# A change to a kernel

A Trainium2 kernel in Tile. Each change is traced through the code before it is run; then its result is given, and at the end why.

## The inputs

From the reference program:

~~~python
D_MODEL = 1024
BATCH = 1
SEQ = 512
DEPTH = 1
GLA_HEADS = 4
GLA_DK = D_MODEL // (2 * GLA_HEADS)
GLA_DV = D_MODEL // GLA_HEADS
GLA_GATE_RANK = 16
GLA_GATE_NORM = 16.0
GLA_CHUNK = 64
MLA_HEADS = 8
MLA_Q_RANK = 3 * D_MODEL // 8
MLA_KV_RANK = D_MODEL // 4
MLA_NOPE = D_MODEL // 16
MLA_ROPE = D_MODEL // 32
MLA_V = D_MODEL // MLA_HEADS
MLA_QBLOCK = 128
ROPE_THETA = 10000.0
D_FF = 4 * D_MODEL
EPS = 1e-6
POS_OFFSET_MAX = 1024
GLA_QK_W = GLA_HEADS * GLA_DK
GLA_V_W = GLA_HEADS * GLA_DV
MLA_QK_HEAD = MLA_NOPE + MLA_ROPE
SPLITS = (GLA_QK_W, GLA_QK_W, GLA_V_W, GLA_V_W, GLA_GATE_RANK, GLA_GATE_RANK,
          MLA_Q_RANK, MLA_KV_RANK, MLA_ROPE, D_MODEL, D_MODEL)
D_IN = sum(SPLITS)
SPLIT_IDX = tuple(int(i) for i in np.cumsum(SPLITS)[:-1])
kernel_name = 'hybrid_gla_mla_sqrelu_block'
_drawn_inputs = setup_inputs
def setup_inputs(seed: int = 0) -> dict:
    key = jax.random.key(seed)
    ks = jax.random.split(key, 24)
    f32 = jnp.float32
    L = DEPTH
    nrm = lambda k, shape, fan: jax.random.normal(k, shape, f32) * (fan ** -0.5)
    gain = lambda k, shape: 1.0 + 0.02 * jax.random.normal(k, shape, f32)
    x = jax.random.normal(ks[0], (BATCH, SEQ, D_MODEL), f32)
    positions = (jnp.arange(SEQ, dtype=jnp.int32)[None, :]
                 + jax.random.randint(ks[1], (BATCH, 1), 0, POS_OFFSET_MAX, dtype=jnp.int32))
    return {
        'x': x,
        'positions': positions,
        'g_mix': gain(ks[2], (L, D_MODEL)),
        'w_in': nrm(ks[3], (L, D_MODEL, D_IN), D_MODEL),
        'w_gate_f': nrm(ks[4], (L, GLA_GATE_RANK, GLA_QK_W), GLA_GATE_RANK),
        'b_gate_f': 0.1 * jax.random.normal(ks[5], (L, GLA_QK_W), f32),
        'w_gate_b': nrm(ks[6], (L, GLA_GATE_RANK, GLA_QK_W), GLA_GATE_RANK),
        'b_gate_b': 0.1 * jax.random.normal(ks[7], (L, GLA_QK_W), f32),
        'g_gla': gain(ks[8], (L, GLA_V_W)),
        'g_q': gain(ks[9], (L, MLA_Q_RANK)),
        'w_uq': nrm(ks[10], (L, MLA_Q_RANK, MLA_HEADS * MLA_QK_HEAD), MLA_Q_RANK),
        'g_kv': gain(ks[11], (L, MLA_KV_RANK)),
        'w_ukv': nrm(ks[12], (L, MLA_KV_RANK, MLA_HEADS * (MLA_NOPE + MLA_V)), MLA_KV_RANK),
        'w_out': nrm(ks[13], (L, D_MODEL, D_MODEL), D_MODEL),
        'g_mlp': gain(ks[14], (L, D_MODEL)),
        'w_ff1': nrm(ks[15], (L, D_MODEL, D_FF), D_MODEL),
        'w_ff2': nrm(ks[16], (L, D_FF, D_MODEL), D_FF),
        'g_final': gain(ks[17], (D_MODEL,)),
    }
def setup_inputs(seed=0):
    import zlib
    import numpy as np
    out = dict(_drawn_inputs(seed))
    spreads = {}
    factors = {'g_mix': 3.978,
     'b_gate_f': 5.384,
     'b_gate_b': 5.509,
     'g_gla': 8.0,
     'g_q': 8.0,
     'g_kv': 8.0,
     'g_mlp': 3.284,
     'g_final': 2.864}
    for name, (base, spread) in spreads.items():
        noise = np.random.default_rng([zlib.crc32(name.encode()), seed]).standard_normal(out[name].shape)
        drawn = base * np.exp(spread * noise) if base else spread * noise
        out[name] = __import__('jax').numpy.asarray(drawn.astype(out[name].dtype))
    for name, factor in factors.items():
        out[name] = (out[name] * factor).astype(out[name].dtype)
    return out
~~~

## The kernel

This version passes the check below. Parts that the changes do not touch are left out, as marked.

~~~python
from contextlib import ExitStack
import numpy as np
import concourse.bacc as bacc
import concourse.bass as bass
import concourse.tile as tile
from concourse import bass_utils, mybir
from concourse._compat import with_exitstack
from concourse.masks import make_identity
F32 = mybir.dt.float32
F32R = mybir.dt.float32r
I32 = mybir.dt.int32
AF = mybir.ActivationFunctionType
ALU = mybir.AluOpType
AX = mybir.AxisListType
P = 128
S = 512
NT = S // P
D = 1024
KD = D // P
DFF = 4096
EPS = 1e-6
GH, GDV = 4, 256
MH, NOPE, ROPE, MV = 8, 64, 32, 128
HALF = ROPE // 2
QK_SCALE = float((NOPE + ROPE) ** -0.5)
GQ_SCALE = float(P ** -0.5)
INV_NORM = 1.0 / 16.0
C_GQ, C_GK, C_GV, C_GR = 0, 512, 1024, 2048
C_ZG = 3072
C_CQ, C_CKV, C_KR = 3104, 3488, 3744
C_ZA, C_ZB = 3776, 4800
# ... lines 32 to 34 left out
INV_TWO_PI = float(1.0 / (2.0 * np.pi))
ROUND_MAGIC = 12582912.0
K_INV, K_SIGN = 0, 1
def shape_constants():
    c = np.zeros((P, 2), np.float32)
    p = np.arange(P)
    inv = np.power(np.float32(10000.0), -(np.arange(HALF, dtype=np.float32) / np.float32(HALF)))
    c[:, K_INV] = inv[p % HALF]
    c[:, K_SIGN] = np.where(p % ROPE < HALF, -1.0, 1.0)
    return c
@with_exitstack
def tile_block(ctx: ExitStack, tc: tile.TileContext, t, out: bass.AP):
    nc = tc.nc
    sb = ctx.enter_context(tc.tile_pool(name="sb", bufs=1))
    pp = ctx.enter_context(tc.tile_pool(name="pp", bufs=4, space=bass.MemoryType.PSUM))
    serial = [0]
    def tl(shape, dt, tag, bufs, name):
# ... lines 52 to 58 stand in the diff
        return tl([P, n], dt, "sm", 24, name)
    def ps(tag, name):
        serial[0] += 1
        return pp.tile([P, S], F32, tag=tag, bufs=4, name=f"{name}_{serial[0]}")
    def one(shape, dt, name):
        return sb.tile(shape, dt, tag=name, bufs=1, name=name)
    def raw(x):
        return x.bitcast(F32)
    def mm3(acc, lh, ll, rh, rl, start, stop, onto=False):
        nc.tensor.matmul(acc, lh, rh, start=start, stop=False, skip_group_check=onto)
        nc.tensor.matmul(acc, lh, rl, start=False, stop=False, skip_group_check=onto)
        nc.tensor.matmul(acc, ll, rh, start=False, stop=stop, skip_group_check=onto)
    def split(hi, lo, src, rest=nc.vector):
        nc.scalar.activation(hi, src, AF.Copy)
        rest.tensor_tensor(lo, src, raw(hi), op=ALU.subtract)
    def split_scaled(hi, lo, src, scale):
        nc.scalar.activation(hi, src, AF.Copy, scale=scale)
        nc.vector.scalar_tensor_tensor(lo, src, scale, raw(hi), op0=ALU.mult, op1=ALU.subtract)
# ... lines 77 to 82 left out
    def traced():
        return len(nc.cur_bb.bb.instructions)
    def in_program_order(start, engines=None):
        prev = {}
        for ins in nc.cur_bb.bb.instructions[start:]:
            if engines is not None and ins.engine not in engines:
                continue
            before = prev.get(ins.engine)
            if before is not None:
                issued_after(ins, before)
            prev[ins.engine] = ins.name
    PE_ONLY = (mybir.EngineType.PE,)
    SPLITTERS = (mybir.EngineType.Activation, mybir.EngineType.DVE)
    def goes_behind(late, early, engines):
        ins = nc.cur_bb.bb.instructions
        for e in engines:
            a, b = [[i for i in ins[x:y] if i.engine == e] for x, y in (early, late)]
            if a and b:
                issued_after(b[0], a[-1].name)
    ident = one([P, P], F32, "ident")
    make_identity(nc, ident)
    after = one([P, P], F32, "after")
    nc.gpsimd.memset(after, 1.0)
    nc.gpsimd.affine_select(
        after, after, pattern=[[-1, P]], compare_op=ALU.is_gt, fill=0.0, base=0, channel_multiplier=1
# ... lines 108 to 114 left out
    mhalf = one([P, 1], F32, "mhalf")
    nc.gpsimd.memset(mhalf, -0.5)
    nc.scalar.preload_act_table_set("exp_and_others")
    V_GLA, V_Q, V_KV, V_MLP, V_BF, V_BB, V_MIX, V_CST = 0, 8, 11, 13, 21, 25, 29, 37
    gvec = one([P, 48], F32, "gvec")
    nc.scalar.dma_start(gvec[:, 0 : V_CST + 2], t["columns"])
    gmix, cst = gvec[:, V_MIX : V_MIX + 8], gvec[:, V_CST : V_CST + 2]
# ... lines 122 to 144 left out
    class Flipped:
        def __init__(self, gains, name):
            self.gains, self.name = gains, name
            self.out = [u4(f"{name}T{k}") for k in range(KD)]
            self.banks = {}
        def rows(self, i, xs):
            half = i // 2
            if half not in self.banks:
                self.banks[half] = [ps("mm", f"{self.name}b{half}{j}") for j in range(4)]
            for k in range(KD):
                at = (k // 4) * 256 + (i % 2) * P
# ... lines 156 to 158 left out
        def evacuate(self, half, ks=range(KD)):
            tok = slice(half * 256, half * 256 + 256)
            for k in ks:
                hl = self.out[k]
                src = self.banks[half][k % 4][:, (k // 4) * 256 : (k // 4) * 256 + 256]
                split_scaled(hl[:, 0, tok], hl[:, 1, tok], src, self.gains[:, k : k + 1])
    def stage(nk, nw, name):
        wf = tl([P, nk, nw], F32, "wf", 3, f"{name}f")
        return wf
    def halves(nk, nw, name):
        wh = tl([P, nk, nw], F32R, "wh", 4, f"{name}h")
        wl = tl([P, nk, nw], F32R, "wl", 4, f"{name}l")
        return wh, wl
    def weights(src, name):
        k, w = src.shape
        nk = k // P
        wf = stage(nk, w, name)
        nc.sync.dma_start(wf, src.rearrange("(k p) w -> p k w", p=P))
        wh, wl = halves(nk, w, name)
        split(wh, wl, wf)
        return wh, wl
    w_in = t["w_in"][0]
    def proj_begin(w, col, name, tag="mm"):
        wh, wl = weights(w[:, col : col + P], name)
        return wh, wl, ps(tag, name)
    def proj_run(begun, src, half=None, ks=range(KD)):
        wh, wl, acc = begun
        c = slice(0, S) if half is None else slice(half * 256, half * 256 + 256)
        for k in ks:
            mm3(acc[:, c], wh[:, k, :], wl[:, k, :], src[k][:, 0, c], src[k][:, 1, c], k == 0, k == KD - 1)
        return acc
    def proj_T(col, name):
        return proj_run(proj_begin(w_in, col, name), xT)
    r_x, r_x2 = one([P, NT], F32, "r_x"), one([P, NT], F32, "r_x2")
    R = one([P, S], F32, "R")
    def feature_rstd(sq, n, name, scaled=False):
        return rstd_diag(feature_sums(sq, name), n, name, scaled)
    def feature_sums(sq, name, tag="at"):
        tot = ps(tag, f"{name}ss")
        for j in range(NT):
            nc.tensor.matmul(tot[:, j : j + 1], sq[:, j * P : (j + 1) * P], ones[:, 0:1], start=True, stop=True)
        return tot
    def rstd_diag(tot, n, name, scaled):
        r = r_x if name == "x" else sm(f"{name}r")
        if scaled:
            nc.vector.scalar_tensor_tensor(r, tot[:, 0:NT], 1.0 / n, r_x2, op0=ALU.mult, op1=ALU.mult)
            nc.vector.tensor_scalar(r, r, EPS, None, op0=ALU.add)
        else:
            nc.vector.tensor_scalar(r, tot[:, 0:NT], 1.0 / n, EPS, op0=ALU.mult, op1=ALU.add)
        nc.gpsimd.tensor_tensor(r, r, mhalf.to_broadcast([P, NT]), op=ALU.pow)
        if scaled:
            nc.vector.tensor_tensor(r, r, r_x, op=ALU.mult)
        rh, rl = sm(f"{name}rh", dt=F32R), sm(f"{name}rl")
        nc.vector.tensor_copy(rh, r)
        nc.vector.tensor_tensor(rl, r, raw(rh), op=ALU.subtract)
        diag = u4(f"{name}dg", F32R, (P, 2, NT, P))
        for x, c in ((0, raw(rh)), (1, rl)):
            nc.vector.tensor_tensor(
                diag[:, x], ident.unsqueeze(1).to_broadcast([P, NT, P]),
                c.unsqueeze(2).to_broadcast([P, NT, P]), op=ALU.mult,
            )
        return diag
    def spread(diag, name, tag="at"):
        rs = ps(tag, f"{name}rs")
        for x in range(2):
            nc.tensor.matmul(
                rs, ones_r, diag[:, x].rearrange("p a b -> p (a b)"), start=x == 0, stop=x == 1
            )
        return rs
    xT = [u4(f"xT{k}") for k in range(KD)]
    xraw = [u2(f"x{k}") for k in range(KD)]
# ... lines 230 to 255 stand in the diff
        nc.scalar.activation(q, xraw[k], AF.Square)
        if before is not None:
            nc.vector.tensor_tensor(q, q, before, op=ALU.add)
        return q
    for k in range(KD):
        wh, wl = (vh[k // 2][x][:, k % 2, :] for x in range(2))
        if k == 0:
            nc.vector.tensor_copy(wh, vraw[k])
            split_scaled(xT[k][:, 0, :], xT[k][:, 1, :], xraw[k], gmix[:, k : k + 1])
            nc.vector.tensor_tensor(wl, vraw[k], raw(wh), op=ALU.subtract)
        else:
# ... lines 267 to 285 stand in the diff
        nc.vector.tensor_tensor(
            gates[d][64:128, :], wg_raw[d][64:128, :], raw(gates[d][64:128, :]), op=ALU.subtract
        )
    gla_gain = one([P, 8], F32, "gla_gain")
    nc.vector.tensor_scalar(gla_gain, gvec[:, V_GLA : V_GLA + 8], 0.5, None, op0=ALU.mult)
    kr, kswap = u2("kr"), u2("kswap")
    z4 = u2("z4", F32R)
    def z_chunk():
        wf = stage(KD, 64, "wz")
        w3 = w_in.rearrange("(k p) w -> p k w", p=P)
        nc.sync.dma_start(wf[:, :, 0:32], w3[:, :, C_ZG : C_ZG + 32])
        nc.sync.dma_start(wf[:, :, 32:64], w3[:, :, C_KR : C_KR + 32])
        w, _ = halves(KD, P, "wz")
        split(w[:, :, 0:64], w[:, :, 64:128], wf)
        acc = ps("at", "zk")
        for k in range(KD):
            for x in range(2):
                nc.tensor.matmul(
                    acc, w[:, k, :], xT[k][:, x, :], start=k == 0 and x == 0, stop=k == KD - 1 and x == 1
                )
        both = u2("zkl")
        nc.scalar.activation(both[0:64, :], acc[64:128, :], AF.Copy)
        nc.vector.tensor_tensor(both[0:64, :], acc[0:64, :], both[0:64, :], op=ALU.add)
        nc.vector.tensor_tensor(kr[0:64, :], both[0:64, :], R[0:64, :], op=ALU.mult)
        nc.scalar.activation(z4[0:32, :], kr[0:32, :], AF.Copy)
        nc.vector.tensor_tensor(z4[32:64, :], kr[0:32, :], raw(z4[0:32, :]), op=ALU.subtract)
        nc.vector.tensor_copy(z4[64:128, :], raw(z4[0:64, :]))
# ... lines 313 to 325 stand in the diff
            nc.vector.tensor_scalar(m, acc, bias, 0.0, op0=ALU.add, op1=ALU.min)
            ms.append(m)
        nc.scalar.activation(l, l, AF.Exp, scale=-1.0)
        nc.scalar.activation(l, l, AF.Ln, bias=1.0)
        return {d: decays(d, l[:, i], ms[i]) for i, d in enumerate(("f", "b"))}
    def decays(d, l, m):
        sign = 1.0 if d == "f" else -1.0
        rr = tl([P, NT, P + 1], F32, "rr", 2, f"rr{d}")
        nc.gpsimd.memset(rr[:, :, 0:1], 0.0)
        for j in range(NT):
            c = slice(j * P, (j + 1) * P)
            nc.vector.tensor_tensor_scan(rr[:, j, 1:], m[:, c], l[:, c], 0.0, ALU.add, ALU.subtract)
        dif = u2(f"dif{d}", F32, (P, NT, P))
        off = 1 if d == "f" else 0
        mid = rr[:, :, 64:65]
        nc.vector.tensor_tensor(
            dif, rr[:, :, off : off + P], mid.to_broadcast([P, NT, P]), op=ALU.subtract
        )
        ee = u4(f"ee{d}", F32, (P, 2, NT, P))
        nc.scalar.activation(ee[:, 0], dif, AF.Exp, scale=sign * INV_NORM)
        nc.scalar.activation(ee[:, 1], dif, AF.Exp, scale=-sign * INV_NORM)
        v3 = tl([P, 3, NT], F32, "v3", 4, f"v3{d}")
        nc.gpsimd.tensor_copy(v3[:, 0, :], rr[:, :, 64])
        nc.gpsimd.tensor_tensor(v3[:, 1, :], rr[:, :, P], rr[:, :, 64], op=ALU.subtract)
        nc.gpsimd.tensor_copy(v3[:, 2, :], rr[:, :, P])
# ... lines 351 to 367 stand in the diff
                    parts[d][0][:, x].rearrange("p a b -> p (a b)"), op=ALU.mult,
                )
        nxt = u4("qk2", F32, (P, 2, NT, P))
        far = u4("qk3", F32, (P, 2, NT, P))
        def times(dst, src, coef):
            nc.gpsimd.tensor_tensor(dst, src, coef.unsqueeze(2).to_broadcast([P, 2, P]), op=ALU.mult)
        cf = {}
        for d in ("f", "b"):
            e3 = parts[d][1]
            fq, fk = (e3[:, 0], e3[:, 1]) if d == "f" else (e3[:, 1], e3[:, 0])
            eT = e3[:, 2]
            odd, even = slice(1, 4, 2), slice(0, 4, 2)
            qs, ks = (odd, even) if d == "f" else (even, odd)
            times(nxt[:, 0, qs], near[d][:, 0, qs], fq[:, qs])
            times(nxt[:, 1, ks], near[d][:, 1, ks], fk[:, ks])
            c3 = tl([P, 2, NT], F32, "c3", 4, f"c3{d}")
            lo, hi = slice(0, 2), slice(2, 4)
            qs, ks = (hi, lo) if d == "f" else (lo, hi)
            if d == "f":
                nc.gpsimd.tensor_copy(c3[:, 0, 2:3], fq[:, 2:3])
                nc.gpsimd.tensor_tensor(c3[:, 0, 3:4], fq[:, 3:4], eT[:, 2:3], op=ALU.mult)
                nc.gpsimd.tensor_tensor(c3[:, 1, 0:1], fk[:, 0:1], eT[:, 1:2], op=ALU.mult)
                nc.gpsimd.tensor_copy(c3[:, 1, 1:2], fk[:, 1:2])
            else:
                nc.gpsimd.tensor_tensor(c3[:, 0, 0:1], fq[:, 0:1], eT[:, 1:2], op=ALU.mult)
                nc.gpsimd.tensor_copy(c3[:, 0, 1:2], fq[:, 1:2])
                nc.gpsimd.tensor_copy(c3[:, 1, 2:3], fk[:, 2:3])
                nc.gpsimd.tensor_tensor(c3[:, 1, 3:4], fk[:, 3:4], eT[:, 2:3], op=ALU.mult)
            times(far[:, 0, qs], near[d][:, 0, qs], c3[:, 0, qs])
            times(far[:, 1, ks], near[d][:, 1, ks], c3[:, 1, ks])
        return near, nxt, far
    def gla_scores(near, nxt, far):
        bd = ps("at", "bd")
        for j in range(NT):
            nc.tensor.matmul(
                bd[:, j * P : (j + 1) * P], near["b"][:, 1, j], near["b"][:, 0, j], start=True, stop=True
            )
        bds = u2("bds")
        nc.scalar.activation(bds, bd, AF.Copy)
        res = []
        for j in range(NT):
            sc = ps("at", f"sc{j}")
            dj = slice(j * P, (j + 1) * P)
            n = j + 1 if j % 2 == 0 else j - 1
            far_q = slice(2, 4) if j < 2 else slice(0, 2)
            far_c = slice(2 * P, 4 * P) if j < 2 else slice(0, 2 * P)
            nc.tensor.matmul(sc[:, dj], near["f"][:, 1, j], near["f"][:, 0, j], start=True, stop=True)
            nc.tensor.matmul(sc[:, n * P : (n + 1) * P], nxt[:, 1, j], nxt[:, 0, n], start=True, stop=True)
            nc.tensor.matmul(
                sc[:, far_c], far[:, 1, j], far[:, 0, far_q].rearrange("p a b -> p (a b)"),
                start=True, stop=True,
            )
            nc.vector.copy_predicated(sc[:, dj], after.bitcast(I32), bds[:, dj])
            hl = u4(f"sc{j}")
# ... lines 422 to 498 stand in the diff
            if j == 0:
                begun = proj_begin(w_in, col, f"{name}0")
                proj_run(begun, xT, None, range(KD // 2))
                yield
                acc = proj_run(begun, xT, None, range(KD // 2, KD))
            else:
                acc = proj_T(col + j * P, f"{name}{j}")
            c = u2(f"{name}c{j}")
            nc.scalar.activation(c, acc, AF.Copy, scale=gvec[:, gcol + j : gcol + j + 1])
            s = u2(f"{name}s{j}")
            nc.scalar.activation(s, acc, AF.Square)
            if sqs:
                nc.vector.tensor_tensor(s, s, sqs[-1], op=ALU.add)
            cs.append(c)
            sqs.append(s)
        yield
        diag = feature_rstd(sqs[-1], n * P, name, True)
        yield
        rs = spread(diag, name, "mm")
        res = []
        for j in range(n):
            nc.vector.tensor_tensor(cs[j], cs[j], rs, op=ALU.mult)
            hl = u4(f"{name}hl{j}")
# ... lines 522 to 527 left out
        acc = ps("mm", name)
# ... lines 529 to 551 left out
    def rotary_q():
        accs = []
        for x in range(2):
            wf = stage(3, P, f"wr{x}")
            lo = NOPE + x * HALF
# ... lines 557 to 563 left out
        res = []
        for x in range(2):
            a, b = u2(f"roa{x}"), u2(f"rob{x}")
            ta, tb = (cos, sin) if x == 0 else (sin, cos)
# ... lines 568 to 570 left out
            hl = u4(f"ro{x}")
# ... lines 572 to 574 left out
    def rotary_k():
# ... lines 576 to 581 left out
        res = []
# ... lines 583 to 592 left out
    def up_units(pr):
# ... lines 594 to 604 left out
        wh, wl = halves(2, 384, f"wk{pr}")
        src = wk.rearrange("p k (h e) -> p k h e", h=2)
# ... lines 607 to 611 left out
        for i in range(2):
            q = u4(f"q{pr}{i}")
            h = (2 * pr + i) * HALF
            for x in range(2):
                at = NOPE + x * HALF
# ... lines 617 to 629 left out
        for j in range(2):
            acc = ps("mm", f"uv{pr}{j}")
            for i in range(2):
                tok = slice((2 * j + i) * P, (2 * j + i + 1) * P)
# ... lines 634 to 636 left out
            hl = u4(f"v{pr}{j}", F32R, (P, 2, 2, 256))
# ... lines 638 to 643 left out
    def att_scores(head, qt):
        q, kb, _, _ = heads[head]
        tok = slice(qt * P, (qt + 1) * P)
        acc = ps("at", f"s{head}{qt}")
# ... lines 648 to 650 left out
        nc.vector.tensor_reduce(top, acc, axis=AX.X, op=ALU.max, negate=True)
        e = u2(f"e{head}{qt}")
        tot = sm("tot", 1)
        nc.scalar.activation(e, acc, AF.Exp, bias=top, accum_out=tot)
# ... lines 655 to 660 left out
    def att_flip(head, qt):
# ... lines 662 to 664 left out
        tp = ps("at", f"tp{head}{qt}")
        for k in range(NT):
            nc.tensor.transpose(tp[:, k * P : (k + 1) * P], e[:, k * P : (k + 1) * P], ident)
        hi, lo = pTs[head, qt // 2]
        c = slice((qt % 2) * P, (qt % 2 + 1) * P)
        split(hi[:, :, c], lo[:, :, c], tp.rearrange("p (k q) -> p k q", k=NT))
    def att_values(head, half):
        if half == 0:
            avs[head] = ps("mm", f"av{head}")
        acc = avs[head]
        hi, lo = pTs.pop((head, half))
        _, _, vs, c = heads[head]
        for k in range(NT):
            vt = vs[k // 2]
            mm3(acc[:, half * 256 : (half + 1) * 256], vt[:, 0, k % 2, c], vt[:, 1, k % 2, c],
                hi[:, k, :], lo[:, k, :], k == 0, k == NT - 1)
        if half == 1:
            y = g2[head]
# ... lines 683 to 701 stand in the diff
            next(ckv_steps)
            marks = [traced()]
            next(cq_steps)
# ... lines 705 to 761 stand in the diff
            att_scores(n // 4, n % 4)
        next(units, None)
        b = n - LAG_B
        if 0 <= b < 4 * MH:
# ... lines 766 to 772 stand in the diff
    for i in range(MH):
        hl = u4(f"mg{i}")
        split_scaled(hl[:, 0, :], hl[:, 1, :], merged[i], 0.5)
        merged[i] = hl
    hrow = []
    for i in range(NT):
        r = u4(f"h{i}", F32, (P, D))
        nc.scalar.dma_start(r, t["x"][0, i * P : (i + 1) * P, :])
        hrow.append(r)
    hparts = {}
    def rows_product(lhs, w, nk, name, first_done, done, flip):
        for c in range(2):
            accs = [ps(("mm", "at")[c], f"{name}{c}{i}") for i in range(NT)]
            def piece(i, k2, wh, wl):
                tok = slice(i * P, (i + 1) * P)
                for kk in range(2):
                    k = 2 * k2 + kk
                    mm3(accs[i], lhs[k][:, 0, tok], lhs[k][:, 1, tok], wh[:, kk, :], wl[:, kk, :],
                        k == 0, k == nk - 1)
            staggered = 2 if c == 1 else 0
            kept = []
# ... lines 794 to 807 left out
            def part(i, which):
                tok = slice(i * P, (i + 1) * P)
# ... lines 810 to 825 left out
        nc.vector.tensor_tensor(hc, acc, hc, op=ALU.add)
# ... lines 827 to 835 left out
    def normed(i):
        at = traced()
        m = ms_rows[i]
        square_half(hrow[i], 1, hparts[i], m)
        rs = row_rstd(hparts[i])
# ... lines 841 to 845 left out
    def flipped(i):
        fm.rows(i, ms_rows[i])
        if i % 2 == 1:
            at = traced()
# ... lines 850 to 852 left out
    NQ = 4
    FQ = DFF // P // NQ
    NP = FQ // 2
    HT = S // 2
# ... lines 857 to 867 left out
    def split_w2(x, name):
        res = []
# ... lines 870 to 874 left out
    def prep(m, qd):
# ... lines 876 to 878 left out
        if m == 2:
            res = split_w2(B21, f"b2_{qd}")
# ... lines 881 to 899 left out
        res = split_w2(B11, f"b4_{qd}")
# ... lines 901 to 926 left out
        g1 = u4(f"ga{qd}{p}")
# ... lines 928 to 938 left out
        lo, hi = slice(0, HT), slice(HT, S)
# ... lines 940 to 944 left out
    def block_product(m, left, right, accs, begin, rb, cols=slice(0, S), out_cols=slice(0, S)):
        tok = slice(rb * P, (rb + 1) * P)
        for p in range(NP):
            lh, ll = left[p][m]
# ... lines 949 to 965 left out
    def out_left(i):
        o, rs = ms_rows[i], hparts[i][:, 3:4]
        nc.vector.scalar_tensor_tensor(o[:, 0:S], hrow[i][:, 0:S], rs, gfin[:, 0:S], op0=ALU.mult, op1=ALU.mult)
    def out_store(i):
        o, rs = ms_rows[i], hparts[i][:, 3:4]
# ... lines 971 to 973 left out
    def last_rows(left, right4, right2, x_accs):
        begun = traced()
        for rb in range(2):
# ... lines 977 to 979 left out
        e_accs = [ps("mm", f"ge{rb}") for rb in range(2)]
        parts = e_accs[1], ps("at", "gend")
# ... lines 982 to 1000 left out
    early = [proj_begin(w1, j * P, f"f0{j}", "at") for j in range(2)]
# ... lines 1002 to 1012 left out
    for qd in range(NQ):
        last = qd == NQ - 1
        left, right = [], {}
# ... lines 1016 to 1021 left out
        right[5] = prep(5, qd)
# ... lines 1023 to 1025 left out
        xs_ = [ps("at", f"gx{qd}{rb}") for rb in range(2)]
        zs_ = [ps("at", f"gz{qd}{rb}") for rb in range(2)]
        for n, m in enumerate(ORDER):
# ... lines 1029 to 1032 left out
            if m == 2:
                accs, begin = [ps("mm", f"gw{qd}{rb}") for rb in range(2)], True
# ... lines 1035 to 1037 left out
            else:
                accs, begin = (zs_, m == 5) if m in (5, 3) else (xs_, m == 1)
            adding = traced()
            for rb in range(2):
                block_product(m, left, right[m], accs, begin, rb)
                upper, lower = rb, 2 + rb
                if m in (1, 2):
                    add_rows(upper, 0, accs[rb])
                elif m in (6, 3):
                    add_rows(upper, 1, accs[rb])
                elif m in (5, 7):
                    add_rows(lower, 1, accs[rb])
                if m == 4:
                    add_rows(lower, 0, accs[rb])
                if last and m in (3, 7):
                    out_first(upper if m == 3 else lower)
            if behind:
                added = traced()
# ... lines 1056 to 1062 stand in the diff
    }
    out = nc.dram_tensor("out_0", [1, S, D], F32, kind="ExternalOutput").ap()
    with tile.TileContext(nc) as tc:
        tile_block(tc, t, out)
    return nc
def kernel(**inputs):
# ... lines 1069 to 1074 stand in the diff
        nc, [{f"in_{n}": a for n, a in arrays.items()}], core_ids=[0]
    )
    return res.results[0]["out_0"]
~~~

## The check

Each version is built for the chip and then run in the instruction-level simulator with its race detector on. The run must end, and the outputs must be finite and agree with the reference within bounds. A version can fail by a data race, a semaphore race, a deadlock, NaN or inf, wrong values, a read of memory that it has not written, or a refusal by the build. The simulator fills memory that was never written with NaN and refuses most reads of bytes that still belong to an earlier tile. Tile gives a tile its slot at its first write; tiles of one tag take their slots in the order in which the code first writes them, while other ready work may be reordered; a deadlock over slots is found when the kernel is built.

## Change 1, to the kernel above

~~~diff
--- before.py
+++ after.py
@@ -52,7 +52,7 @@
         serial[0] += 1
         return sb.tile(shape, dt, tag=tag, bufs=bufs, name=f"{name}_{serial[0]}")
     def u2(name, dt=F32, shape=(P, S)):
-        return tl(list(shape), dt, "u2", 25, name)
+        return tl(list(shape), dt, "u2", 29, name)
     def u4(name, dt=F32R, shape=(P, 2, S)):
         return tl(list(shape), dt, "u4", 26, name)
     def sm(name, n=4, dt=F32):
@@ -230,26 +230,22 @@
     vraw = [u2(f"vw{k}") for k in range(KD)]
     for k in range(KD):
         nc.sync.dma_start(xraw[k], t["xt"][k * P : (k + 1) * P, :])
-        nc.sync.dma_start(vraw[k], w_in[k * P : (k + 1) * P, C_GV : C_GV + S])
+        nc.sync.dma_start(vraw[k], t["w_first"][k * P : (k + 1) * P, :])
     load_gates()
-    def v_tiles(pr):
-        return [u4(f"gv{pr}{i}") for i in range(NT)]
-    def v_evict(acc, hl, i):
-        split_scaled(hl[:, 0, :], hl[:, 1, :], acc, r_x[:, i : i + 1])
     fixed = traced()
     warm = ps("at", "warm")
     for _ in range(8):
         nc.tensor.matmul(warm[:, :P], ident, ident, start=True, stop=True)
-    v_accs = [ps("mm", f"gv0{i}") for i in range(NT)]
-    vh = [halves(2, S, f"gv0{k}") for k in range(KD // 2)]
+    f_accs = [ps("mm", f"first{i}") for i in range(NT)]
+    vh = [halves(2, S, f"first{k}") for k in range(KD // 2)]
     sq = None
-    def values_with(k):
+    def first_with(k):
         hi, lo = xT[k][:, 0, :], xT[k][:, 1, :]
         wh, wl = vh[k // 2][0][:, k % 2, :], vh[k // 2][1][:, k % 2, :]
-        for x, (a, b) in enumerate(((hi, wh), (hi, wl), (lo, wh))):
+        for x, (a, b) in enumerate(((wh, hi), (wl, hi), (wh, lo))):
             for i in range(NT):
                 nc.tensor.matmul(
-                    v_accs[i], a[:, i * P : (i + 1) * P], b, start=k == 0 and x == 0, stop=k == KD - 1 and x == 2
+                    f_accs[i], a[:, i * P : (i + 1) * P], b, start=k == 0 and x == 0, stop=k == KD - 1 and x == 2
                 )
     def add_square(k, before):
         q = u2(f"sq{k}")
@@ -267,19 +263,33 @@
             split_scaled(xT[k][:, 0, :], xT[k][:, 1, :], xraw[k], gmix[:, k : k + 1])
             split(wh, wl, vraw[k])
         if k < 6:
-            values_with(k)
+            first_with(k)
         if k:
             sq = add_square(k - 1, sq)
     sq = add_square(KD - 1, sq)
     x_tot = feature_sums(sq, "x")
-    values_with(6)
-    values_with(7)
+    first_with(6)
+    first_with(7)
     x_diag = rstd_diag(x_tot, D, "x", False)
     nc.vector.tensor_tensor(r_x2, r_x, r_x, op=ALU.mult)
     nc.scalar.activation(R, spread(x_diag, "x"), AF.Copy)
-    v = v_tiles(0)
-    for i in range(NT):
-        v_evict(v_accs[i], v[i], i)
+    r_half = one([P, NT], F32, "r_half")
+    nc.vector.tensor_scalar(r_half, r_x, 0.5, None, op0=ALU.mult)
+    def gated(acc, name):
+        z = u2(f"z{name}")
+        nc.vector.tensor_tensor(z, acc, R, op=ALU.mult)
+        th = u2(f"t{name}")
+        nc.scalar.activation(th, z, AF.Tanh, scale=0.5)
+        return z, th
+    def qk_normed(h, x, acc):
+        n = u2(f"{'gq' if x == 0 else 'gk'}n{h}")
+        if x == 0:
+            nc.vector.scalar_tensor_tensor(n, acc, GQ_SCALE, R, op0=ALU.mult, op1=ALU.mult)
+        else:
+            nc.vector.tensor_tensor(n, acc, R, op=ALU.mult)
+        return n
+    qk = {(0, x): qk_normed(0, x, f_accs[x]) for x in range(2)}
+    g2 = [gated(f_accs[2 + x], f"b{x}")[1] for x in range(2)]
     in_program_order(fixed)
     for d in ("f", "b"):
         nc.scalar.activation(gates[d], wg_raw[d], AF.Copy)
@@ -313,13 +323,13 @@
         for a, b in ((32, 48), (48, 32)):
             nc.sync.dma_start(kswap[a + 32 : a + 48, :], kr[b : b + HALF, :])
             nc.sync.dma_start(kr[a + 32 : a + 48, :], kr[a : a + HALF, :])
-    def gate_parts(h):
+    def gate_parts(h, tag="at"):
         l = u4("l", F32)
         ms = []
         for i, d in enumerate(("f", "b")):
             bcol = (V_BF if d == "f" else V_BB) + h
             bias = gvec[:, bcol : bcol + 1]
-            acc = ps("at", f"gate{d}")
+            acc = ps(tag, f"gate{d}")
             nc.tensor.matmul(acc, gates[d][:, h * P : (h + 1) * P], z4, start=True, stop=True)
             nc.scalar.activation(l[:, i], acc, AF.Abs, bias=bias)
             m = u2(f"m{d}")
@@ -351,17 +361,15 @@
         e3 = tl([P, 3, NT], F32, "e3", 4, f"e3{d}")
         nc.scalar.activation(e3, v3, AF.Exp, scale=INV_NORM)
         return ee, e3
+    def project_qk(h, x):
+        col, name = ((C_GQ, "gq"), (C_GK, "gk"))[x]
+        qk[h, x] = qk_normed(h, x, proj_T(col + h * P, f"{name}{h}"))
     def gla_qk(h, parts):
         near = {}
         for d in ("f", "b"):
             near[d] = u4(f"qk{d}", F32, (P, 2, NT, P))
-        for x, (col, name) in enumerate(((C_GQ, "gq"), (C_GK, "gk"))):
-            acc = proj_T(col + h * P, f"{name}{h}")
-            n = u2(f"{name}n{h}")
-            if x == 0:
-                nc.vector.scalar_tensor_tensor(n, acc, GQ_SCALE, R, op0=ALU.mult, op1=ALU.mult)
-            else:
-                nc.vector.tensor_tensor(n, acc, R, op=ALU.mult)
+        for x in range(2):
+            n = qk.pop((h, x))
             for d in ("f", "b"):
                 nc.vector.tensor_tensor(
                     near[d][:, x].rearrange("p a b -> p (a b)"), n,
@@ -422,77 +430,140 @@
             split(hl[:, 0, :], hl[:, 1, :], sc)
             res.append(hl)
         return res
-    def gla_v(pr):
-        accs = [ps("mm", f"gv{pr}{i}") for i in range(NT)]
-        col = C_GV + pr * S
-        res = v_tiles(pr)
-        def piece(i, k2, wh, wl):
-            tok = slice(i * P, (i + 1) * P)
-            for kk in range(2):
-                k = 2 * k2 + kk
-                mm3(accs[i], xT[k][:, 0, tok], xT[k][:, 1, tok], wh[:, kk, :], wl[:, kk, :], k == 0, k == KD - 1)
-        kept = []
-        for k2 in range(KD // 2):
-            wh, wl = weights(w_in[k2 * 2 * P : (k2 + 1) * 2 * P, col : col + S], f"gv{pr}{k2}")
-            if k2 >= 2:
-                kept.append((k2, wh, wl))
-                continue
-            for i in range(NT):
-                piece(i, k2, wh, wl)
-        for i in range(NT):
-            for k2, wh, wl in kept:
-                piece(i, k2, wh, wl)
-            v_evict(accs[i], res[i], i)
-        return res
-    def gated(acc, name):
-        z = u2(f"z{name}")
-        nc.vector.tensor_tensor(z, acc, R, op=ALU.mult)
-        th = u2(f"t{name}")
-        nc.scalar.activation(th, z, AF.Tanh, scale=0.5)
-        return z, th
-    def gla_g1(h, js=(0, 1)):
-        res = []
-        for j in js:
-            f = 2 * h + j
-            z, th = gated(proj_T(C_GR + f * P, f"gr{f}"), f"r{f}")
-            g1 = u2(f"g1{f}")
-            nc.vector.scalar_tensor_tensor(g1, th, 1.0, z, op0=ALU.add, op1=ALU.mult)
-            _, ta = gated(proj_T(C_ZA + f * P, f"za{f}"), f"a{f}")
-            nc.vector.scalar_tensor_tensor(g1, ta, 1.0, g1, op0=ALU.add, op1=ALU.mult)
-            res.append(g1)
-        return res
+    SEVEN = (1, 2, 5, 6, 3, 7, 4)
+    LO, HI = slice(0, 256), slice(256, S)
+    x_left = []
+    def x_sums():
+        for p in range(KD // 2):
+            a, b = xraw[p], xraw[p + KD // 2]
+            for u, k in ((a, p), (b, p + KD // 2)):
+                nc.scalar.activation(u, u, AF.Copy, scale=gmix[:, k : k + 1])
+            y, z = u2(f"xy{p}"), u2(f"xz{p}")
+            add = nc.gpsimd.tensor_tensor
+            add(y[:, LO], a[:, HI], b[:, HI], op=ALU.add)
+            add(y[:, HI], y[:, LO], a[:, LO], op=ALU.subtract)
+            add(z[:, LO], a[:, LO], a[:, HI], op=ALU.subtract)
+            add(z[:, HI], b[:, LO], y[:, HI], op=ALU.subtract)
+            sy, sz = u4(f"xsy{p}"), u4(f"xsz{p}")
+            split(sy[:, 0], sy[:, 1], y)
+            split(sz[:, 0], sz[:, 1], z)
+            upper, lower = xT[p], xT[p + KD // 2]
+            x_left.append({m: (src[:, 0, c], src[:, 1, c]) for m, src, c in (
+                (1, upper, LO), (2, lower, LO), (4, lower, HI), (5, sy, LO), (6, sy, HI), (7, sz, LO), (3, sz, HI),
+            )})
+    class Seven:
+        def __init__(self, col, name, sink):
+            self.col, self.name, self.sink = col, name, sink
+            self.blocks, self.right = [None] * 4, {}
+        def load(self, x):
+            self.blocks[x] = [u4(f"{self.name}w{x}{g}", F32, (P, 2, S)) for g in range(2)]
+            for g in range(2):
+                r = ((x // 2) * 4 + 2 * g) * P
+                c = self.col + (x % 2) * S
+                nc.sync.dma_start(
+                    self.blocks[x][g], w_in[r : r + 2 * P, c : c + S].rearrange("(k p) w -> p k w", p=P)
+                )
+        def less(self, dst, x, y):
+            for g in range(2):
+                nc.gpsimd.tensor_tensor(
+                    self.blocks[dst][g], self.blocks[x][g], self.blocks[y][g], op=ALU.subtract
+                )
+        def prepare(self, m):
+            x = {1: 0, 2: 2, 5: 0, 6: 0, 3: 3, 7: 1, 4: 2}[m]
+            if m == 5:
+                self.less(0, 1, 0)
+            elif m == 6:
+                self.less(0, 3, 0)
+            elif m == 3:
+                self.less(2, 2, 0)
+            elif m == 7:
+                self.less(1, 3, 1)
+            self.right[m] = []
+            for g in range(2):
+                wh, wl = halves(2, S, f"{self.name}{m}{g}")
+                split(wh, wl, self.blocks[x][g])
+                self.right[m].append((wh, wl))
+        def product(self, m):
+            if m == 1:
+                self.xs = [ps("at", f"{self.name}x{rb}") for rb in range(2)]
+                self.c11, self.c12, self.c22 = ([u2(f"{self.name}{c}") for _ in range(2)] for c in "abc")
+            elif m == 2:
+                self.ws = [ps("mm", f"{self.name}w{rb}") for rb in range(2)]
+            elif m == 5:
+                self.zs = [ps("at", f"{self.name}z{rb}") for rb in range(2)]
+            accs = {2: "ws", 5: "zs", 3: "zs"}.get(m, "xs")
+            accs = getattr(self, accs)
+            begin = m in (1, 2, 5)
+            right = self.right.pop(m)
+            for rb in range(2):
+                acc, tok = accs[rb], slice(rb * P, (rb + 1) * P)
+                for p in range(KD // 2):
+                    lh, ll = x_left[p][m]
+                    wh, wl = right[p // 2]
+                    mm3(acc, lh[:, tok], ll[:, tok], wh[:, p % 2, :], wl[:, p % 2, :],
+                        begin and p == 0, p == KD // 2 - 1, not begin)
+                if m in (1, 5, 6):
+                    c = {1: self.c11, 5: self.c22, 6: self.c12}[m][rb]
+                    nc.scalar.activation(c, acc, AF.Copy)
+                elif m == 4:
+                    self.sink(2 + rb, 0, acc, u2(f"{self.name}d"))
+                else:
+                    c = {2: self.c11, 3: self.c12, 7: self.c22}[m][rb]
+                    nc.vector.tensor_tensor(c, acc, c, op=ALU.add)
+                    self.sink(rb + (2 if m == 7 else 0), int(m != 2), c, c)
+    g1, v = {}, {}
+    def gr_rows(i, half, src, dst):
+        th = u2(f"tr{i}{half}")
+        nc.scalar.activation(th, src, AF.Tanh, scale=r_half[:, i : i + 1])
+        nc.vector.scalar_tensor_tensor(dst, th, 1.0, src, op0=ALU.add, op1=ALU.mult)
+        g1[i, half] = dst
+    def za_rows(i, half, src, dst):
+        nc.scalar.activation(dst, src, AF.Tanh, scale=r_half[:, i : i + 1])
+        g = g1[i, half]
+        nc.vector.scalar_tensor_tensor(g, dst, 1.0, g, op0=ALU.add, op1=ALU.mult)
+    def gv_rows(i, half, src, dst):
+        v[i, half] = u4(f"gv{half}{i}")
+        split_scaled(v[i, half][:, 0, :], v[i, half][:, 1, :], src, r_x[:, i : i + 1])
     def mla_g2(f):
         return gated(proj_T(C_ZB + f * P, f"zb{f}"), f"b{f}")[1]
-    def gla_out(h, sc, v, g1, name):
-        accs = [ps("at", f"{name}o{j}") for j in range(2)]
+    def gla_out(h, sc):
+        half, at = h // 2, (h % 2) * GDV
+        accs = [ps("at", f"gla{h}o{j}") for j in range(2)]
+        c = slice(at, at + GDV)
+        for i in range(NT):
+            o = accs[i // 2][:, (i % 2) * GDV : (i % 2 + 1) * GDV]
+            tok = slice(i * P, (i + 1) * P)
+            for j in range(NT):
+                mm3(o, sc[j][:, 0, tok], sc[j][:, 1, tok], v[j, half][:, 0, c], v[j, half][:, 1, c],
+                    j == 0, j == NT - 1)
+        tot = sm(f"gla{h}ss")
+        for i in range(NT):
+            o = accs[i // 2][:, (i % 2) * GDV : (i % 2 + 1) * GDV]
+            junk = u2(f"gla{h}sq")
+            nc.scalar.activation(junk[:, 0:GDV], o, AF.Square, accum_out=tot[:, i : i + 1])
+            g = g1[i, half][:, c]
+            nc.vector.tensor_tensor(g, o, g, op=ALU.mult)
+        nc.gpsimd.tensor_scalar(tot, tot, 1.0 / GDV, EPS, op0=ALU.mult, op1=ALU.add)
+        nc.gpsimd.tensor_tensor(tot, tot, mhalf.to_broadcast([P, NT]), op=ALU.pow)
+        nc.gpsimd.tensor_tensor(tot, tot, r_x, op=ALU.mult)
+        for i in range(NT):
+            g = g1[i, half][:, c]
+            nc.gpsimd.tensor_scalar(g, g, tot[:, i : i + 1], None, op0=ALU.mult)
+    def gla_turn(h, early=None):
+        half, at = h // 2, (h % 2) * GDV
+        began = traced()
         for dv in range(2):
-            for j in range(NT):
-                at = (h % 2) * GDV + dv * P
-                c = slice(at, at + P)
-                mm3(accs[dv], v[j][:, 0, c], v[j][:, 1, c], sc[j][:, 0, :], sc[j][:, 1, :],
-                    j == 0, j == NT - 1)
-        sq = []
-        for dv in range(2):
-            s = u2(f"{name}sq{dv}")
-            nc.scalar.activation(s, accs[dv], AF.Square)
-            sq.append(s)
             f = 2 * h + dv
-            nc.vector.scalar_tensor_tensor(
-                g1[dv], accs[dv], gla_gain[:, f : f + 1], g1[dv], op0=ALU.mult, op1=ALU.mult
-            )
-        nc.vector.tensor_tensor(sq[0], sq[0], sq[1], op=ALU.add)
-        return sq[0]
-    def gla_rstd(sq, g1, name, early):
-        at = traced()
-        tot = feature_sums(sq, name, "mm")
+            tp = ps("at", f"y1{f}")
+            for i in range(NT):
+                nc.tensor.transpose(
+                    tp[:, i * P : (i + 1) * P], g1[i, half][:, at + dv * P : at + (dv + 1) * P], ident
+                )
+            y = u2(f"y1{f}")
+            nc.scalar.activation(y, tp, AF.Copy, scale=gla_gain[:, f : f + 1])
+            y1.append(y)
         if early is not None:
-            goes_behind((at, traced()), early, PE_ONLY)
-        return rstd_diag(tot, GDV, name, False), g1, name
-    def gla_norm(diag, g1, name):
-        rs = spread(diag, name, "mm")
-        for dv in range(2):
-            nc.vector.tensor_tensor(g1[dv], g1[dv], rs, op=ALU.mult)
-        return g1
+            goes_behind((began, traced()), early, PE_ONLY)
     def latent(col, n, gcol, name):
         cs, sqs = [], []
         for j in range(n):
@@ -683,19 +754,41 @@
             nc.vector.scalar_tensor_tensor(y, y, 1.0, acc, op0=ALU.add, op1=ALU.mult)
             nc.gpsimd.tensor_tensor(y, y, y1[head], op=ALU.add)
             merged[head] = y
-    y1, g2 = [], []
+    y1 = []
+    def zb_gate(f):
+        g2.append(gated(proj_T(C_ZB + f * P, f"zb{f}"), f"b{f}")[1])
     z_chunk()
-    g1 = gla_g1(0, (0,))
-    parts = gate_parts(0)
-    g1 += gla_g1(0, (1,))
-    waiting = None
+    sevens = [Seven(C_GR, "gr", gr_rows), Seven(C_ZA, "za", za_rows), Seven(C_GV, "gv", gv_rows)]
+    for x in (0, 2, 1, 3):
+        sevens[0].load(x)
+    x_sums()
+    zb_gate(2)
+    steps = [(a, m) for a in range(3) for m in SEVEN]
+    ordered = traced()
+    for a, m in steps[:2]:
+        sevens[a].prepare(m)
+    for n, (a, m) in enumerate(steps):
+        if n + 2 < len(steps):
+            b, mm = steps[n + 2]
+            if a + 1 < 3:
+                for x in {3: (0,), 7: (2, 1), 4: (3,)}.get(m, ()):
+                    sevens[a + 1].load(x)
+            sevens[b].prepare(mm)
+        if m == 4 and a < 2:
+            zb_gate(3 + a)
+        if m == 4 and a == 2:
+            project_qk(1, 0)
+        sevens[a].product(m)
+        if a == 2 and m == 3:
+            parts = gate_parts(0, "mm")
+    in_program_order(ordered, PE_ONLY)
+    near, nxt, far = gla_qk(0, parts)
+    scored = None
     for h in range(GH):
         last = h == GH - 1
-        if h:
-            g1 = gla_g1(h)
+        began = traced()
         if h == GH - 2:
             cos, sin = rotary_tables()
-        near, nxt, far = gla_qk(h, parts)
         if last:
             ckv_steps, cq_steps = latent(C_CKV, 2, V_KV, "ckv"), latent(C_CQ, 3, V_Q, "cq")
             next(ckv_steps)
@@ -705,57 +798,46 @@
             marks.append(traced())
             next(ckv_steps)
             marks.append(traced())
-            waiting = gla_rstd(*waiting, (marks[1], marks[2]))
-            marks.append(traced())
             next(cq_steps)
             goes_behind((marks[1], marks[2]), (marks[0], marks[1]), PE_ONLY)
-            goes_behind((marks[3], traced()), (marks[2], marks[3]), PE_ONLY)
+            goes_behind((marks[2], traced()), (marks[1], marks[2]), PE_ONLY)
             ckv = next(ckv_steps)
-            y1 += gla_norm(*waiting)
             next(cq_steps)
-        if h == 2:
-            v = gla_v(1)
-        if h == 2:
-            began = traced()
-            sc = gla_scores(near, nxt, far)
-            waiting = gla_rstd(*waiting, (began, traced()))
-            g2.append(mla_g2(2 * h))
-        else:
-            began = traced()
-            zb = proj_T(C_ZB + 2 * h * P, f"zb{2 * h}")
-            projected = traced()
-            sc = gla_scores(near, nxt, far)
-            scored = traced()
-            goes_behind((projected, scored), (began, projected), PE_ONLY)
-            if h == 1:
-                waiting = gla_rstd(*waiting, (projected, scored))
-            g2.append(gated(zb, f"b{2 * h}")[1])
+            zb = proj_T(C_ZB + 6 * P, "zb6")
+        projected = traced()
+        sc = gla_scores(near, nxt, far)
+        scored = traced()
+        goes_behind((projected, scored), (began, projected), PE_ONLY)
+        if h:
+            gla_turn(h - 1, (projected, scored))
         if last:
+            g2.append(gated(zb, "b6")[1])
             spreading = traced()
             cq = next(cq_steps)
             goes_behind((spreading, traced()), (projected, scored), PE_ONLY)
             kbuf = rotary_k()
-            zb = proj_begin(w_in, C_ZB + (2 * h + 1) * P, f"zb{2 * h + 1}")
+            zb = proj_begin(w_in, C_ZB + 7 * P, "zb7")
             at = traced()
             proj_run(zb, xT, None, range(3))
             mid = traced()
             ro = rotary_q()
             goes_behind((mid, traced()), (at, mid), PE_ONLY)
-            g2.append(gated(proj_run(zb, xT, None, range(3, KD)), f"b{2 * h + 1}")[1])
-        else:
-            g2.append(mla_g2(2 * h + 1))
-            parts = gate_parts(h + 1)
-            if h:
-                y1 += gla_norm(*waiting)
-        if last:
+            g2.append(gated(proj_run(zb, xT, None, range(3, KD)), "b7")[1])
             for _ in up_units(0):
                 pass
-        waiting = gla_out(h, sc, v, g1, f"gla{h}"), g1, f"gla{h}"
+            gla_out(h, sc)
+        else:
+            project_qk(h + 1, 1)
+            parts = gate_parts(h + 1)
+            gla_out(h, sc)
+            if h == 0:
+                zb_gate(5)
+            if h < 2:
+                project_qk(h + 2, 0)
+            near, nxt, far = gla_qk(h + 1, parts)
     LAG_B, LAG_C = 3, 6
     units = iter(())
     for n in range(4 * MH + LAG_C):
-        if n == LAG_B + 6:
-            y1 += gla_norm(*waiting)
         if n % 8 == 1 and n // 8 + 1 < MH // 2:
             units = up_units(n // 8 + 1)
         if n < 4 * MH:
@@ -766,7 +848,7 @@
             flips = traced()
             att_flip(b // 4, b % 4)
             if b == 0:
-                waiting = gla_rstd(*waiting, (flips, traced()))
+                gla_turn(GH - 1, (flips, traced()))
         c = n - LAG_C
         if c >= 0 and c % 2 == 1:
             att_values(c // 4, (c % 4) // 2)
@@ -1056,7 +1138,7 @@
                 right[ahead] = prep(ahead, qd)
                 goes_behind((added, traced()), (adding, added), SPLITTERS[1:])
 def build(arrays):
-    nc = bacc.Bacc("TRN2", target_bir_lowering=False, num_devices=1)
+    nc = bacc.Bacc("TRN2", target_bir_lowering=False, num_devices=1, dynamic_dma_scratch_size=8192)
     t = {
         n: nc.dram_tensor(f"in_{n}", list(a.shape), mybir.dt.from_np(a.dtype), kind="ExternalInput").ap()
         for n, a in arrays.items()
@@ -1069,6 +1151,10 @@
     arrays = {n: np.ascontiguousarray(a) for n, a in inputs.items()}
     columns = [arrays.pop(n)[0].reshape(-1, P) for n in ("g_gla", "g_q", "g_kv", "g_mlp", "b_gate_f", "b_gate_b", "g_mix")]
     arrays["columns"] = np.ascontiguousarray(np.concatenate([np.concatenate(columns).T, shape_constants()], axis=1))
+    w = arrays["w_in"][0]
+    arrays["w_first"] = np.ascontiguousarray(
+        np.concatenate([w[:, C_GQ : C_GQ + P], w[:, C_GK : C_GK + P], w[:, C_ZB : C_ZB + 2 * P]], axis=1)
+    )
     arrays["xt"] = np.ascontiguousarray(arrays["x"][0].T)
     nc = build(arrays)
     res = bass_utils.run_bass_kernel_spmd(
~~~

### Trace

1. Hunks in order.
 - Tag `u2` goes from 25 to 29 slots.
 - The value start-up becomes `first_with` on `w_first`, with four `mm` banks `f_accs`. `r_half`, `gated` and `qk_normed` are added.
 - `gate_parts` takes a bank tag.
 - `project_qk` is split from `gla_qk`.
 - `x_sums` and `Seven` replace `gla_v` and `gla_g1`. They use u4 blocks, `wh`/`wl` pairs, two `mm` and four `at` banks.
 - `gla_out` is row-wise and `gla_turn` transposes.
 - The driver loop over `steps` is new and ends with `in_program_order(ordered, PE_ONLY)`.
 - The DMA scratch is 8192, and the input `w_first` is added.

2. Start-up. `first_with` uses `wh[:, i*P:(i+1)*P]` as the stationary operand and `xT` as the moving one, so `f_accs[i]` is feature block i by 512 tokens. `w_first` concatenates q0, k0, zb0 and zb1, 512 columns, which matches `vraw`. `f_accs[0..1]` feed `qk[0,0..1]` and `f_accs[2..3]` feed `g2[0..1]`. `R` is written before `qk_normed` reads it. This place is sound.

3. Is the seven-product algebra right? `y` LO = A21+A22 and HI = that minus A11; `z` LO = A11-A21 and HI = A12 minus `y` HI. On the right, block 0 becomes B12-B11, then B22 minus that (T2). Block 2 becomes B21-T2, the negated T4, and block 1 becomes B22-B12.
 - m=1 and m=2 give C11.
 - `xs` after 6 is M1+M6. `zs` after 3 is M5+M3, and their sum is C12.
 - `xs` after 7, plus the saved M5, is C22. `xs` after 4 is C21.
 Later products have `start` false in a bank where only the first product set `first_mm`. The Trainium skill's PSUM page says a matmul without it adds where the bit is set, and engine reads leave the bits alone. The values agree.

4. Is the missing row scale restored? `gr_rows` leaves `(th+1)*src` without r, and `gla_out` multiplies `tot` by `r_x` after the power. `gla_gain` still holds the 0.5. The product `sc[j][:,0,tok]` by `v[j,half]` gives [128 queries, 256]. Two groups share a bank, but the first is complete before the second starts. The result is right.

5. u2 count. After `z_chunk`: xraw 8, qk 2, g2 2, kr, kswap and z4, 15 in all beside `gates`. `x_sums` adds 2 and frees 2 per trip. During za, again beside `gates`: 3 + 2 + 4 + g1 8 = 17, plus 6 gives 23. During gv, beside `gates` too: 18 + 6 = 24. The head turns reach about 25. All are under 29.

6. u4 count. xT 8, `xsy`/`xsz` 8 and blocks 8 make 24. At a=2, m=2 two `gv` tiles make 26, exactly the slot count, if no left-out tile stands in u4. Block 0 is freed by prepare(3), and blocks 1 and 3 by prepare(7). Where `gates` lives is left out. The `dst` tile of `gv_rows` for m=4 is never written and so never takes a slot.

7. Space. u2 grows by 8192 bytes and the scratch request is 8192. If the default is the 16 KiB of the skill's SBUF page, that gives 8192 back. `r_half` adds a few bytes. The total cannot be formed because some `one` tiles are left out.

8. Now the `wh` and `wl` tags, four slots each: `tl([P, nk, nw], F32R, "wh", 4, ...)`. Each `prepare` makes two `halves` pairs, so it takes two slots of each tag. The pairs are released only after `product` of the same step.
 - Before the loop, steps 0 and 1 are prepared: 4 slots, full.
 - n=0: prepare(step 2) needs two slots and must wait for product(0), traced just after it. Product(0) needs only step 0's pairs, so it can go first and the wait resolves.
 - n=3, a middle trip: steps 3 and 4 hold the four, and prepare(5) waits for product(3). It resolves likewise.

9. n=6 (a=0, m=4) is different. The traced order is `sevens[b].prepare(mm)` for step 8, then `if m == 4 and a < 2: zb_gate(3 + a)`, then `sevens[a].product(m)` for step 6. Does the gate's weight tile find a slot?
 - Step 6's pairs hold two slots, and step 7's pairs, prepared at n=5 in the slots that product(5) frees, hold the other two.
 - Step 8's two `wh` tiles need slots that product(6) releases.
 - `zb_gate(3)` calls `proj_T`, then `weights`, then `halves`, one more `wh`. By the order of first writes within a tag it comes behind step 8's tiles. Even ahead of them, no slot would be free.
 - `in_program_order(ordered, PE_ONLY)` puts every TensorE instruction traced since `ordered` behind the one traced before it, so product(6)'s first matmul is behind the last matmul of zb3.

10. Is there an escape? Step 7's pairs are read only by product(7), which is later on the chain. Step 6's pairs are read by product(6), behind zb3. zb3's matmuls read a `wh` that is not yet placed. The cycle is: zb3 `wh` → slot from product(6) → TensorE order → zb3 matmul → zb3 `wh`. No unlucky timing is needed. The body of `issued_after` is left out, but its use shows an ordering edge. The same shape returns at n=13 with `zb_gate(4)` and at n=20 for `project_qk(1, 0)`. At n=20 no step is prepared ahead (22 is out of range). Step 20 holds two slots and step 19's are free, so that one resolves.

11. Is `zb_gate(2)` caught? It is traced before the first prepares and before `ordered`, so its slot is freed normally. `gate_parts(0, "mm")` uses no weights.

12. Remaining places, briefly. At the first head turns the `goes_behind` over (`began`, `projected`) gets an empty early range and adds nothing. `gla_turn(3)` comes behind the first flip and before `y1[6]` is read. The `g2` order 0 to 7 is kept. The GpSimd operands in `gla_out` are all in SBUF.

13. Weighing: the arithmetic, u2 and u4 stand. The four-slot `wh`/`wl` cycle at n=6 is certain on any schedule and is met while the build schedules, before any value is computed. The space total is only a residual doubt. The forecast is a deadlock over slots found at build.

Verdict before the run: it deadlocks (chance of passing: 9 in 100).

### Result

The version deadlocked.

~~~text
DeadlockException: Deadlock detected!
Tile rrf_315_1624 (needed by I-1625, InstMemset from kernel.py::344) is waiting for a slot of tag 'rr' of pool 'sb' (bufs=2); all of that tag's slots are held by rrb_273_1399, rrf_268_1382.
Tile gk1f_305_1578 (needed by I-1579, InstDMACopy from kernel.py::176) is waiting for a slot of tag 'wf' of pool 'sb' (bufs=3); all of that tag's slots are held by gq1f_280_1448, zb3f_161_775, zb4f_219_1102.
Tile gvw20_205_1044 (needed by I-1046, InstDMACopy from kernel.py::463) is waiting for a slot of tag 'u4' of pool 'sb' (bufs=26); all of that tag's slots are held by gvw00_199_1002, gvw01_200_1003, xT0_1_83, xT1_2_84, xT2_3_85, xT3_4_86, xT4_5_87, xT5_6_88, xT6_7_89, xT7_8_90, xsy0_79_410, xsy1_83_424, xsy2_87_438, xsy3_91_452, xsz0_80_411, xsz1_84_425, xsz2_88_439, xsz3_92_453, zaw00_137_671, zaw01_138_672, zaw10_147_719, zaw11_148_720, zaw20_145_715, zaw21_146_716, zaw30_155_763, zaw31_156_764.
Tile za20h_157_767 (needed by I-769, InstActivation from kernel.py::72) is waiting for a slot of tag 'wh' of pool 'sb' (bufs=4); all of that tag's slots are held by gr40h_139_675, gr41h_141_679, za10h_149_723, za11h_151_727.
If the tiles on a line above must be live at the same time, raise bufs= for their tag or give some of them another tag.
  line 1159, in kernel: nc = build(arrays)
  line 1147, in build: with tile.TileContext(nc) as tc:
~~~

## Trying a fix

Step 9 found it: za20h is step 8's tile; gr40h and gr41h are step 6's, za10h and za11h step 7's. The `rr`, `wf` and `u4` lines follow from it. product(6), then the gate, then prepare(8) resolves it; n=13 likewise. A gate behind prepare(8) would wait for product(7).

~~~diff
--- before.py
+++ after.py
@@ -769,4 +769,9 @@
         sevens[a].prepare(m)
     for n, (a, m) in enumerate(steps):
+        sevens[a].product(m)
+        if m == 4 and a < 2:
+            zb_gate(3 + a)
+        if m == 4 and a == 2:
+            project_qk(1, 0)
         if n + 2 < len(steps):
             b, mm = steps[n + 2]
@@ -775,9 +780,4 @@
                     sevens[a + 1].load(x)
             sevens[b].prepare(mm)
-        if m == 4 and a < 2:
-            zb_gate(3 + a)
-        if m == 4 and a == 2:
-            project_qk(1, 0)
-        sevens[a].product(m)
         if a == 2 and m == 3:
             parts = gate_parts(0, "mm")
~~~

product(6) needs only step 6's pairs and frees two slots; zb3 takes one, and step 8's second pair waits for zb3's matmuls, which wait for nothing later. The same order serves n=13. The `u4` count still peaks at 26 when the first two `gv` tiles are written beside all eight blocks. The space total and values that the deadlock hid remain the main doubts, together with the left-out lines of the later heads. Chance of passing: 75 in 100.

The patched version passed the check.

The run confirms that the deadlock is gone and that no value or space fault was behind it; the patched version was not run on a chip. The patch cures the fault. It gives up the trace position of every `prepare` ahead of the current product, though with the gates kept at n=6 and n=13 only the `prepare` calls there needed it. At n=20 `project_qk(1, 0)` moved too, where no cycle stood, and so did every `load` call; the moves were not tested separately.

## Why change 1 failed

A slot of tag `wh` goes to tiles in the order of their first writes, and `in_program_order(ordered, PE_ONLY)` puts each product's matmuls behind every matmul traced earlier since `ordered`. So an extra projection's tile must find its slot without the release of tiles that only later matmuls read. The rule comes from the stated slot order, the PE chain in the code and the message's list of holders.

Before the change, the code that this loop replaces, `gla_g1` and `gla_v`, prepared no weights two steps ahead under such a chain: `proj_T` traced a projection's matmuls directly after its weights, and the two pairs that `gla_v` kept had no other projection between them and their matmuls.

On a chip. The build stops while the instructions are being ordered, so no program exists and nothing reaches a chip.

The trace in hindsight. The forecast of a deadlock was right. Steps 8 to 10 decided it. One detail of step 5 is loose: a trip of `x_sums` takes two u2 slots and releases four, the two `xraw` tiles and `y` and `z`, as its own later sums assume; the verdict does not rest on it. The seven-product algebra, the 8192 bytes of four u2 slots, and n=6 and n=13 as the cyclic trips hold.

Step 10 rested on `issued_after`, whose body is left out; the result supports reading it as an order. Step 6's doubt over u4 is eased: the 26 printed holders are 8 xT, 8 xsy/xsz, 8 zaw and 2 gvw, with no gate tile. Step 7's open space total is settled by the patched version, which keeps the same pools and passed. Step 5's "about 25" was not summed.

To carry over. When weight tiles are prepared steps ahead under a forced TensorE order, count the slots of their tag at each inserted extra product: its tile must be obtainable without the release of tiles read only by matmuls chained behind it.
